# A change to a kernel

A Trainium2 kernel in raw Bass. Each change is traced through the code before it is run; then its result is given, and at the end why.

## The inputs

From the reference program:

~~~python
D_MODEL = 1024
BATCH = 1
SEQ = 512
DEPTH = 1
CHUNK = 64
Q_BLOCK = 128
ROPE_THETA = 10000.0
EPS = 1e-6
GN_EPS = 1e-5
NEG_BIG = -1e30
A_HEADS = 8
A_HEAD_DIM = 64
IDX_HEADS = 8
IDX_DIM = 64
TOPK_MAX = 256
A_WIDTH = A_HEADS * A_HEAD_DIM
R_HEADS = 4
R_QK_DIM = 128
R_V_DIM = 256
R_WIDTH = R_HEADS * R_V_DIM
D_FF = 2816
PLE_DIM = 256
IN_SPLITS = (
    A_HEADS * A_HEAD_DIM,
    A_HEAD_DIM,
    A_HEAD_DIM,
    IDX_HEADS * IDX_DIM,
    IDX_DIM,
    IDX_HEADS,
    R_HEADS * R_QK_DIM,
    R_HEADS * R_QK_DIM,
    R_HEADS * R_V_DIM,
    R_HEADS * R_V_DIM,
    D_MODEL,
    D_MODEL,
)
IN_WIDTH = sum(IN_SPLITS)
N_MIXERS = 4
NORM_EPS = 1e-6
GLA_HEADS = 4
GLA_DK = D_MODEL // 2
GLA_DV = D_MODEL
GLA_RANK = 16
GLA_TAU = 16.0
GLA_CHUNK = 64
GLA_IN = 2 * GLA_DK + 2 * GLA_DV + GLA_RANK
RWKV_HEAD = 64
RWKV_HEADS = D_MODEL // RWKV_HEAD
RWKV_DECAY_RANK = 64
RWKV_A_RANK = 64
RWKV_GATE_RANK = 128
RWKV_GN_EPS = 64e-5
RWKV_SHIFT_MIXES = 6
SB_HEADS = 16
def setup_inputs(seed=0):
    out = dict(first_inputs(seed))
    for name, value in second_inputs(seed + 1).items():
        if name != "x":
            out[name + "_2"] = value
    return out
def setup_inputs(seed=0):
    import zlib
    import numpy as np
    out = dict(_drawn_inputs(seed))
    spreads = {}
    factors = {'ffn1_norm': 3.48,
     'ret_gn': 4.979,
     'ffn2_norm': 3.613,
     'ple_norm': 31.231,
     'l0_gla_out_norm_2': 5.097,
     'l0_norm2_2': 4.155,
     'l0_ffn_conv_b_2': 4.284,
     'final_norm_2': 8.376}
    for name, (base, spread) in spreads.items():
        noise = np.random.default_rng([zlib.crc32(name.encode()), seed]).standard_normal(out[name].shape)
        drawn = base * np.exp(spread * noise) if base else spread * noise
        out[name] = jnp.asarray(drawn.astype(out[name].dtype))
    for name, factor in factors.items():
        out[name] = (out[name] * factor).astype(out[name].dtype)
    return out
~~~

## The kernel

This version passes the check below. Parts that the changes do not touch are left out, as marked.

~~~python
from contextlib import ExitStack
import numpy as np
import concourse.bass as bass
from concourse import mybir
F32 = mybir.dt.float32
F32R = mybir.dt.float32r
I32 = mybir.dt.int32
ALU = mybir.AluOpType
ACT = mybir.ActivationFunctionType
AX_X = mybir.AxisListType.X
P = 128
S = 512
NT = S // P
D = 1024
KD = D // P
FF = 2816
KF = FF // P
CHUNK = 64
TOPK = min(256, S // 4)
TOPK_STEPS = 8
A_HEADS, A_DIM = 8, 64
AVW = A_DIM + A_HEADS
R_HEADS, R_QK, R_V = 4, 128, 256
G_HEADS, G_DK, G_DV, G_RANK, G_TAU = 4, 128, 256, 16, 16.0
# ... lines 25 to 29 left out
RING = 4
BANKS = 4
SLAB = 8 * P
# ... lines 33 to 43 left out
NCOLS = sum(n for _, n in VECTORS)
C_ID, C_MASK, C_INV_A, C_INV_R, C_SGN_A, C_SGN_R, NCONST = 0, P, P + CHUNK, P + CHUNK + 1, P + CHUNK + 2, P + CHUNK + 3, P + CHUNK + 4
# ... lines 46 to 110 left out
        self.first = {}
    def up(self, name):
        self.first[name] = (self.slabs, self.tiles)
# ... lines 114 to 119 left out
        self.first[name] = (self.slabs, self.tiles)
# ... lines 121 to 130 left out
        self.first[name] = (self.slabs, self.tiles)
# ... lines 132 to 139 left out
def layer_program(nc, A, out):
# ... lines 141 to 151 left out
    with ExitStack() as ctx:
        def sb(name, shape, dt=F32, on=ctx):
            return on.enter_context(nc.sbuf_tensor(name, shape, dt))
        def sem(name):
            return ctx.enter_context(nc.semaphore(name))
        w_raw = sb("w_raw", [P, RING, SLAB])
        w_hi = sb("w_hi", [P, RING, SLAB], F32R)
        w_lo = sb("w_lo", [P, RING, SLAB], F32R)
        h = sb("h", [P, KD, S])
        u_hi = sb("u_hi", [P, KD, S], F32R)
        u_lo = sb("u_lo", [P, KD, S], F32R)
        tmp = sb("tmp", [P, 6, S])
        side = sb("side", [P, 2, S])
        ssum = sb("ssum", [P, S])
        rstd = sb("rstd", [P, S])
        ones = sb("ones", [P, P])
        cols = sb("cols", [P, NCOLS])
        consts = sb("consts", [P, NCONST])
# ... lines 170 to 172 left out
        gate_t, up_t, sq = tmp[:, 0:2, :], tmp[:, 2:4, :], tmp[:, 4:6, :]
# ... lines 174 to 211 left out
        with ExitStack() as region:
# ... lines 213 to 215 left out
            with ExitStack() as inner:
                proj = sb("proj", [P, KD, S], F32, inner)
                p_raw = sb("p_raw", [P, 2, S], F32, inner)
                p_hi = sb("p_hi", [P, 2, S], F32R, inner)
                p_lo = sb("p_lo", [P, 2, S], F32R, inner)
# ... lines 221 to 231 left out
        acc = ctx.enter_context(nc.psum_tensor("acc", [P, BANKS, S], F32))
        aux = ctx.enter_context(nc.psum_tensor("aux", [P, 4, S], F32))
        tok_ms, tok_out = aux[:, 0, 16:24], aux[:, 0, 32:40]
        raw_loaded = [sem(f"raw_loaded{i}") for i in range(RING)]
        x_loaded = [sem(f"x_loaded{i}") for i in range(KD)]
        vec_loaded = sem("vec_loaded")
        consts_loaded = sem("consts_loaded")
# ... lines 239 to 243 left out
        hi_ready = sem("hi_ready")
        lo_ready = sem("lo_ready")
        slab_used = sem("slab_used")
        tile_done = sem("tile_done")
        tile_freed = sem("tile_freed")
        u_hi_ready = sem("u_hi_ready")
        u_ready = sem("u_ready")
        sq_ready = sem("sq_ready")
        sq_added = sem("sq_added")
        stat_done = sem("stat_done")
        ms2_ready = sem("ms2_ready")
        diag_ready = sem("diag_ready")
        rstd_spread = sem("rstd_spread")
# ... lines 257 to 259 left out
        dve_step = sem("dve_step")
# ... lines 261 to 263 left out
        hid_ready = sem("hid_ready")
# ... lines 265 to 300 left out
        plain_copied = sem("plain_copied")
# ... lines 302 to 308 left out
        gke_ready = sem("gke_ready")
        gs_done = sem("gs_done")
        gsc_ready = sem("gsc_ready")
        gkv_done = sem("gkv_done")
        gst_ready = sem("gst_ready")
        go_sq = sem("go_sq")
        gon_ready = sem("gon_ready")
# ... lines 316 to 322 stand in the diff
        for s in MIX:
            if s[0] == "rlo":
                split_steps += [(s, 0), (s, 1)]
            elif s[0] in ("attend", "mg"):
                split_steps += [(s, 0)]
        split_steps += [(("gt", c), 0) for c in range(KD)]
        made_steps = [s for s in split_steps if s[0][0] != "attend"]
# ... lines 330 to 334 left out
        for s in attend_steps:
            pt_base[s] = sum(2 * (t[1] + 1) for t in attend_steps[:attend_steps.index(s)])
        FFNS = 3
        def nth(steps, step):
            return steps.index(step)
# ... lines 340 to 358 left out
        def blk(b):
            return slice(b * P, (b + 1) * P)
# ... lines 361 to 364 left out
        def _(sp):
            def load(n, src):
                if n >= RING:
                    sp.wait_ge(lo_ready, n - RING + 1)
                sp.dma_start(w_raw[:, n % RING, 0:plan.width[n]], src).then_inc(raw_loaded[n % RING], 16)
            def load_up(name, w, first=0):
                n0 = plan.first[name][0]
                with sp.Fori(first // RING, 2 * KF // RING) as i:
                    for j in range(RING):
                        sp.wait_ge(lo_ready, i * RING + (n0 + j - RING + 1))
                        sp.dma_start(w_raw[:, (n0 + j) % RING, :], w[i * RING + j]).then_inc(raw_loaded[(n0 + j) % RING], 16)
            def load_down(name, w):
                n0 = plan.first[name][0]
                with sp.Fori(0, 2) as i:
                    for j in range(4 * DOWN_SLABS):
                        width, at = plan.width[n0 + j], (j % DOWN_SLABS) * SLAB
# ... lines 381 to 395 stand in the diff
            mix_end = plan.first["up2"][0]
            loaded = [mix0]
            def load_mix(upto):
                while loaded[0] < min(upto, mix_end):
                    n = loaded[0]
                    load(n, A["w_avw"] if n == avw else A["w_mix"][n - mix0 - (n > avw)])
                    loaded[0] += 1
            load_mix(mix0 + 3)
            sp.wait_ge(tile_done, plan.first["mix"][1])
            sp.dma_start(dec[:, :], A["decay"][0]).then_inc(dec_loaded, 16)
            for step in MIX:
                n, t = plan.first[step]
                load_mix(n + 6)
                if step[0] in ROPE:
                    z = nth(rope_steps, step)
                    half = 64 if step[0] in ("rq", "rk") else 32
                    sp.wait_ge(tile_freed, t + 1)
                    for g in range(P // half):
                        to, of = g * half, (g ^ 1) * half
                        sp.dma_start(up_t[to:to + half, z % 2, :], gate_t[of:of + half, z % 2, :]).then_inc(swapped[z % 2], 16)
                if step == ("rot", "kk"):
                    sp.wait_ge(rope_ready, 1)
                    for rows in (slice(0, 64), slice(64, 128)):
                        sp.dma_start(ikd[rows, :], wts[0:64, 0:S]).then_inc(keys_copied, 16)
                        sp.dma_start(akd[rows, :], wts[64:128, 0:S]).then_inc(keys_copied, 16)
                if step[0] == "ry" and step[1] + 1 < R_HEADS:
                    sp.wait_ge(rw_ready, NT * (step[1] + 1))
                    sp.dma_start(dec[:, :], A["decay"][step[1] + 1]).then_inc(dec_loaded, 16)
            load_up("up2", A["w_up2"])
# ... lines 425 to 428 left out
            sp.wait_ge(tile_done, plan.first["ple"][1])
            sp.dma_start(p_raw[:, :, :], A["pT"]).then_inc(ple_loaded, 16)
# ... lines 431 to 440 left out
            for c in range(KD):
                sp.wait_ge(out_ready, c + 1)
                sp.dma_start(out[c], h[:, c, :]).then_inc(out_stored, 16)
            sp.wait_ge(out_stored, 16 * KD)
        @block.gpsimd
        def _(pool):
# ... lines 447 to 449 left out
            def lo_part(slot, width, count):
                pool.wait_ge(hi_ready, count)
                pool.tensor_tensor(w_lo[:, slot, 0:width], w_raw[:, slot, 0:width], w_hi[:, slot, 0:width].bitcast(F32),
                                   ALU.subtract).then_inc(lo_ready, 1)
            def lo_run(n0, n1):
                rounds = (n1 - n0) // RING
                if rounds:
                    with pool.Fori(0, rounds) as i:
                        for j in range(RING):
                            lo_part((n0 + j) % RING, SLAB, i * RING + (n0 + j + 1))
                for n in range(n0 + rounds * RING, n1):
                    lo_part(n % RING, SLAB, n + 1)
            def lo_down(n0):
                with pool.Fori(0, 2) as i:
                    for j in range(4 * DOWN_SLABS):
                        lo_part((n0 + j) % RING, plan.width[n0 + j], i * (4 * DOWN_SLABS) + (n0 + j + 1))
            def rotate(of):
# ... lines 467 to 473 left out
                    pool.wait_ge(rs_done, NT * of[1])
                if kind == "aq":
                    pool.wait_ge(idx_scored, A_HEADS * len(index_units))
                pool.tensor_tensor(dst, x, cos, ALU.mult)
                pool.wait_ge(swapped[z % 2], 16 * sum(2 if s[0] in ("rq", "rk") else 4 for s in rope_steps[z % 2:z + 1:2]))
                pool.tensor_tensor(y, y, sin, ALU.mult).then_inc(rotated, 1)
                pool.wait_ge(rotated, z + 1)
# ... lines 481 to 486 stand in the diff
            for step in MIX:
                slabs = PROJECTS.get(step[0], (0, 0))[0]
                while n < plan.first[step][0] + slabs + RING and n < at("up2"):
                    lo_part(n % RING, plan.width[n], n + 1)
                    n += 1
                if step[0] == "rv":
                    for i in range(2):
                        pool.wait_ge(mean_ready, 2 * step[1] + i + 1)
                        part, mean = rv[:, step[1] % 2, 2 * i:2 * i + 2, :], v_mean[:, 4 * (step[1] % 2) + 2 * i:4 * (step[1] % 2) + 2 * i + 2]
                        pool.tensor_tensor(part, part, mean.unsqueeze(2).to_broadcast([P, 2, R_V]), ALU.add).then_inc(rv_ready, 1)
                if step[0] == "rlo":
                    for half in range(2):
                        pool.wait_ge(split_hi, nth(split_steps, (step, half)) + 1)
                        c = 2 * step[1] + half
                        pool.tensor_tensor(yr_lo[:, c, :], y_sq[:, half, :], yr_hi[:, c, :].bitcast(F32), ALU.subtract).then_inc(yr_ready, 1)
# ... lines 502 to 510 left out
        def _(act):
            done = [0]
            def hi_part(slot, width, count, used):
# ... lines 514 to 516 left out
                act.activation(w_hi[:, slot, 0:width], w_raw[:, slot, 0:width], ACT.Copy).then_inc(hi_ready, 1)
            def split_slabs(upto):
                while done[0] < min(upto, N):
                    n = done[0]
                    used = None
                    if n >= RING:
                        kind, count = plan.release[n - RING]
                        used = (tile_done if kind == "tile" else slab_used, count)
                    hi_part(n % RING, plan.width[n], load_count(n), used)
                    done[0] += 1
            def norm_chunk(k, c, gain, tile=None):
                if tile is not None:
                    act.wait_ge(tile_freed, tile + 1)
                if gain is not None:
                    act.activation(u_hi[:, c, :], h[:, c, :], ACT.Copy, scale=gain).then_inc(u_hi_ready, 1)
                e = SQ[k] + c
                if e >= 2:
                    act.wait_ge(sq_added, e - 1)
                act.activation(sq[:, e % 2, :], h[:, c, :], ACT.Square).then_inc(sq_ready, 1)
            def root_tok(stat):
                act.wait_ge(stat_done, stat)
                act.activation(tok_root[:, 0:NT], aux[:, 0, 0:NT], ACT.Sqrt, bias=eps[:, 0:1], scale=1.0 / D).then_inc(root_ready, 1)
            def root(k):
                act.wait_ge(stat_done, k + 1)
                act.activation(sq[:, 1, :], aux[:, 0, :], ACT.Sqrt, bias=eps[:, 0:1], scale=1.0 / D).then_inc(root_ready, 1)
            def ffn_up(f, name):
                n0, t0 = plan.first[name]
                def pair(b, i2, i4, split_a, split_b):
# ... lines 545 to 548 left out
                    act.activation(hid_hi[:, i2 + b, :], up_t[:, b, :], ACT.Copy).then_inc(prod_hi, 1)
# ... lines 550 to 561 left out
            def conv_up(f, name):
                n0, t0 = plan.first[name]
                def conv_col(vector, i2, p, part):
                    return cols[:, bass.ds(i2 + (COL[vector] + part * KF + p), 1)]
                def last_tap(part, dst, i2, p):
                    act.wait_ge(tile_freed, i2 * 2 + (t0 + 2 * p + part + 1))
                    act.activation(dst, (z_gate, z_up)[part][:, 2:2 + S], ACT.Identity, scale=conv_col("conv_w2", i2, p, part),
                                   bias=conv_col("conv_b", i2, p, part)).then_inc(conv_tap, 1)
                def hidden_hi(i2, p):
                    act.wait_ge(prod_ready, i2 + (f * KF + p + 1))
                    act.activation(hid_hi[:, i2 + p, :], conv_v, ACT.Copy).then_inc(prod_hi, 1)
# ... lines 573 to 583 left out
                pair(0, 0, lambda: split_slabs(n0 + RING + 1), lambda: split_slabs(n0 + RING + 2), True)
                rounds = KF // 2 - 1
                with act.Fori(0, rounds) as i:
                    for p in (1, 2):
                        def ahead(j):
                            n = n0 + RING + j
                            hi_part(n % RING, SLAB, i * 16 + load_count(n), (tile_done, i * 4 + (t0 + j + 1)))
                        pair(i * 2, p, lambda: ahead(2 * p), lambda: ahead(2 * p + 1))
                done[0] = n0 + RING + 2 * (2 * rounds + 1)
                pair(0, KF - 1, lambda: split_slabs(n0 + RING + 2 * KF - 1), lambda: split_slabs(n0 + RING + 2 * KF))
                hidden_hi(0, KF - 1)
            def ffn_down(name, k, gain):
                n0, t0 = plan.first[name]
                for m in range(KD):
                    if m < KD - 1:
                        split_slabs(n0 + DOWN_SLABS * (m + 1) + RING)
                    norm_chunk(k, m, gain(m), t0 + m)
                    if name == "down2" and m == KD - 1:
                        split_slabs(plan.first["ple"][0] + 2)
# ... lines 603 to 609 stand in the diff
                        table(m - 1)
            def table(i):
                dst, scale = TABLES[i][2:]
                act.wait_ge(angle_ready, i + 1)
                act.activation(dst, gate_t[:, 1, :], ACT.Sin, scale=1.0 if scale is None else consts[:, scale:scale + 1]).then_inc(table_ready, 1)
            def split_to_hi(step, half, dst, src):
                act.wait_ge(split_in, nth(made_steps, (step, half)) + 1)
# ... lines 617 to 634 stand in the diff
            ffn_down("down1", 1, lambda m: col("mix_norm", m))
            root_tok(2)
            for step in MIX:
                kind = step[0]
                n, t = plan.first[step]
                if kind in GATES:
                    split_slabs(n + PROJECTS[kind][0] + RING)
# ... lines 642 to 649 left out
                elif kind == "index":
                    nk = (step[1] + 1) * P
                    for hd in range(2 * step[2], 2 * step[2] + 2):
# ... lines 653 to 656 left out
                        act.activation(sq[:, j % 2, 0:nk], aux[:, 2 + j % 2, 0:nk], ACT.Relu, scale=A_DIM ** -0.5).then_inc(idx_relu, 1)
# ... lines 658 to 675 left out
                elif kind == "attend":
                    b = step[1]
                    for g in range(2 * (b + 1)):
                        gg = pt_base[step] + g
                        act.wait_ge(pt_done, gg + 1)
                        act.activation(pt[:, gg % 2, :], aux[:, gg % 2, :], ACT.Copy).then_inc(pt_ready, 1)
                    act.wait_ge(tile_freed, t + 1)
                    act.activation(ya_hi[:, :, blk(b)], tmp[:, 0, :].rearrange("p (c q) -> p c q", c=4), ACT.Copy).then_inc(split_hi, 1)
# ... lines 684 to 728 left out
            for step in GLA:
# ... lines 730 to 752 left out
                elif kind == "gsc":
# ... lines 754 to 757 left out
                    act.activation(gket[:, :, :], aux[:, 3, :].rearrange("p (a b) -> p a b", a=NT), ACT.Copy).then_inc(gke_ready, 1)
                elif kind == "gout":
                    r = step[1]
                    for tt in range(NT):
# ... lines 762 to 764 left out
                        act.activation(sq[:, tt % 2, 0:G_DV], go[:, r, tt, :], ACT.Square,
# ... lines 766 to 776 left out
                split_slabs(n + PROJECTS.get(kind, (0, 0))[0] + RING)
            root(9)
            conv_up(2, "up3")
            ffn_down("down3", 6, lambda m: None)
            root(10)
        @block.vector
        def _(dve):
            step_no = [0]
            def link(ins):
                step_no[0] += 1
                ins.then_inc(dve_step, 1)
                dve.wait_ge(dve_step, step_no[0])
            def col(name, c):
                return cols[:, COL[name] + c:COL[name] + c + 1]
            def norm_chunk(k, c, gain):
                if gain is not None:
# ... lines 793 to 809 stand in the diff
            def newton(dst, x, root):
                link(dve.reciprocal(root, root))
                link(dve.tensor_tensor(x, x, root, ALU.mult))
                link(dve.tensor_tensor(x, x, root, ALU.mult))
                link(dve.tensor_scalar(x, x, -0.5, 1.5, ALU.mult, ALU.add))
                return dve.tensor_tensor(dst, x, root, ALU.mult)
            def rstd_of_norm(roots, count):
                dve.wait_ge(root_ready, roots)
                inverse_root(rstd[:, :], aux[:, 0, :], 1.0 / D, NORM_EPS, sq[:, 0, :], sq[:, 1, :]).then_inc(rstd_ready, 1)
                dve.wait_ge(rstd_ready, count)
            def spread_diag(i, tok):
                return dve.tensor_tensor(sq[:, i, :].rearrange("p (a b) -> p a b", a=NT), ident.unsqueeze(1).to_broadcast([P, NT, P]),
                                         tok.unsqueeze(2).to_broadcast([P, NT, P]), ALU.mult)
            def rstd_by_token(roots, count, k):
                dve.wait_ge(root_ready, roots)
                link(inverse_root(tok_out[:, 0:NT], aux[:, 0, 0:NT], 1.0 / D, NORM_EPS, tok_ms[:, 0:NT], tok_root[:, 0:NT]))
                spread_diag(0, tok_out[:, 0:NT]).then_inc(diag_ready, 1)
                dve.tensor_copy(rstd_tok[:, :], tok_out[:, 0:NT])
                dve.wait_ge(rstd_spread, SPREAD.index(k) + 1)
                dve.tensor_copy(rstd[:, :], aux[:, 1, :]).then_inc(rstd_ready, 1)
                dve.wait_ge(rstd_ready, count)
            def ffn_up(f, name):
                t0 = plan.first[name][1]
                with dve.Fori(0, KF // 2) as i:
                    for b in range(2):
                        dve.wait_ge(tile_done, i * 4 + (t0 + 2 * b + 1))
                        dve.tensor_tensor(gate_t[:, b, :], acc[:, (t0 + 2 * b) % BANKS, :], rstd[:, :], ALU.mult).then_inc(tile_freed, 1)
                        dve.wait_ge(tile_done, i * 4 + (t0 + 2 * b + 2))
                        dve.tensor_tensor(up_t[:, b, :], acc[:, (t0 + 2 * b + 1) % BANKS, :], rstd[:, :], ALU.mult).then_inc(tile_freed, 1)
                        dve.wait_ge(gate_act, i * 2 + (GATES_FFN[f] + b + 1))
                        dve.wait_ge(tile_freed, i * 4 + (t0 + 2 * b + 2))
                        dve.tensor_tensor(up_t[:, b, :], gate_t[:, b, :], up_t[:, b, :], ALU.mult).then_inc(prod_ready, 1)
                        dve.wait_ge(prod_hi, i * 2 + (f * KF + b + 1))
                        dve.tensor_tensor(hid_lo[:, i * 2 + b, :], up_t[:, b, :], hid_hi[:, i * 2 + b, :].bitcast(F32),
                                          ALU.subtract).then_inc(hid_ready, 1)
            def conv_up(f, name):
                t0 = plan.first[name][1]
# ... lines 847 to 850 left out
                def evict(part, i2, p):
                    c = 2 * p + part
                    dve.wait_ge(tile_done, i2 * 2 + (t0 + c + 1))
                    if p:
                        dve.wait_ge(conv_done, i2 * 2 + (c - 1))
                    dve.tensor_tensor((z_gate, z_up)[part][:, 2:2 + S], acc[:, (t0 + c) % BANKS, :], rstd[:, :], ALU.mult).then_inc(tile_freed, 1)
                def taps(part, y, i2, p):
                    z, c = (z_gate, z_up)[part], 2 * p + part
                    dve.wait_ge(conv_tap, i2 * 2 + (c + 1))
                    dve.scalar_tensor_tensor(y, z[:, 1:1 + S], conv_col("conv_w1", i2, p, part), y, ALU.mult, ALU.add).then_inc(conv_step, 1)
                    dve.wait_ge(conv_step, i2 * 2 + (c + 1))
                    dve.scalar_tensor_tensor(y, z[:, 0:S], conv_col("conv_w0", i2, p, part), y, ALU.mult, ALU.add).then_inc(conv_done, 1)
                def product(i2, p):
                    dve.wait_ge(gate_act, i2 + (GATES_FFN[f] + p + 1))
                    dve.wait_ge(conv_done, i2 * 2 + (2 * p + 2))
                    if p:
                        dve.wait_ge(hid_ready, i2 + (2 * KF + 2 + p))
                    dve.tensor_tensor(conv_v, y_gate[p % 2], y_up, ALU.mult).then_inc(prod_ready, 1)
                def hidden_lo(i2, p):
                    dve.wait_ge(prod_hi, i2 + (f * KF + p + 1))
                    dve.tensor_tensor(hid_lo[:, i2 + p, :], conv_v, hid_hi[:, i2 + p, :].bitcast(F32), ALU.subtract).then_inc(hid_ready, 1)
# ... lines 872 to 888 left out
            def table(i):
                inv, quarter = TABLES[i][:2]
                angle, turns = gate_t[:, 1, :], rstd[:, :]
                if i == 0:
                    dve.wait_ge(pos_loaded, 16)
                    dve.wait_ge(consts_loaded, 16)
                else:
                    dve.wait_ge(table_ready, i)
                link(dve.tensor_scalar(angle, gate_t[:, 0, :].bitcast(I32), consts[:, inv:inv + 1], None, ALU.mult))
                link(dve.tensor_scalar(turns.bitcast(I32), angle, 1.0 / TWO_PI, quarter, ALU.mult, ALU.add))
                link(dve.tensor_copy(turns, turns.bitcast(I32)))
                for part in (PI_A, PI_B, PI_C):
                    link(dve.scalar_tensor_tensor(angle, turns, -part, angle, ALU.mult, ALU.add))
                link(dve.tensor_scalar(angle, angle, quarter * TWO_PI, PI_MAX, ALU.add, ALU.min))
                dve.tensor_scalar(angle, angle, -PI_MAX, None, ALU.max).then_inc(angle_ready, 1)
            def ffn_down(name, k, gain, half):
                t0 = plan.first[name][1]
                for m in range(KD):
                    dve.wait_ge(tile_done, t0 + m + 1)
                    dve.scalar_tensor_tensor(h[:, m, :], acc[:, (t0 + m) % BANKS, :], half, h[:, m, :],
                                             ALU.mult, ALU.add).then_inc(tile_freed, 1)
                    norm_chunk(k, m, gain(m))
                    if name == "down1" and m < len(TABLES):
                        table(m)
            def lo_part(step, half, dst, src, hi):
                dve.wait_ge(split_hi, nth(split_steps, (step, half)) + 1)
                dve.tensor_tensor(dst, src, hi.bitcast(F32), ALU.subtract).then_inc(split_ready, 1)
            dve.wait_ge(vec_loaded, 16)
            for c in range(KD):
# ... lines 918 to 924 stand in the diff
            dve.wait_ge(table_ready, 4)
            dve.tensor_copy(cos_r[:, :], up_t[:, 0, :])
            link(dve.tensor_copy(sin_r[:, :], up_t[:, 1, :]))
            for step in MIX:
                kind = step[0]
                n, t = plan.first[step]
                bank = acc[:, t % BANKS, :]
                if kind in PROJECTS:
                    dve.wait_ge(tile_done, t + 1)
# ... lines 934 to 940 left out
                elif kind == "rv":
                    v = rv[:, step[1] % 2, :, :]
                    for i in range(2):
                        dve.wait_ge(tile_done, t + i + 1)
                        part = v[:, 2 * i:2 * i + 2, :]
                        dve.tensor_tensor(part, acc[:, (t + i) % BANKS, :].rearrange("p (a b) -> p a b", a=2),
# ... lines 947 to 961 left out
                elif kind == "index":
# ... lines 963 to 965 left out
                    for hd in range(2 * step[2], 2 * step[2] + 2):
# ... lines 967 to 969 left out
                        if hd == 0:
                            dve.tensor_scalar(score, sq[:, j % 2, 0:nk], w, None, ALU.mult).then_inc(idx_added, 1)
                        else:
                            dve.wait_ge(idx_added, j)
                            dve.scalar_tensor_tensor(score, sq[:, j % 2, 0:nk], w, score, ALU.mult, ALU.add).then_inc(idx_added, 1)
# ... lines 975 to 1035 left out
                elif kind == "attend":
# ... lines 1037 to 1039 left out
                    lo_part(step, 0, ya_lo[:, :, blk(b)], tmp[:, 0, :].rearrange("p (c q) -> p c q", c=4), ya_hi[:, :, blk(b)])
                elif kind == "wa":
                    if step[1]:
                        dve.wait_ge(split_ready, nth(lo_steps, (("mg", step[1] - 1), 0)) + 1)
                    for i in range(2):
                        dve.wait_ge(tile_done, t + i + 1)
                        dve.tensor_copy(gate_t[:, i, :], acc[:, (t + i) % BANKS, :]).then_inc(tile_freed, 1)
# ... lines 1047 to 1049 left out
                elif kind == "mg":
# ... lines 1051 to 1055 left out
                    dve.tensor_tensor(x, x, branch_b[m % 4], ALU.add).then_inc(split_in, 1)
                    lo_part(step, 0, mg_lo[:, m, :], x, mg_hi[:, m, :])
                elif kind == "wout":
                    m = step[1]
                    dve.tensor_tensor(h[:, m, :], bank, h[:, m, :], ALU.add).then_inc(tile_freed, 1)
                    norm_chunk(2, m, col("ffn2_norm", m))
            rstd_of_norm(7, 3)
            ffn_up(1, "up2")
            ffn_down("down2", 3, lambda m: col("ple_norm", m), 0.5)
            link(dve.tensor_tensor(small[:, 48:48 + KD], cols[:, COL["final_norm"]:COL["final_norm"] + KD],
                                   cols[:, COL["l0_norm1"]:COL["l0_norm1"] + KD], ALU.mult))
            link(dve.tensor_tensor(gain_sq, cols[:, COL["final_norm"]:COL["final_norm"] + KD],
                                   cols[:, COL["final_norm"]:COL["final_norm"] + KD], ALU.mult))
# ... lines 1069 to 1075 stand in the diff
                gate = aux[:, 2 + m % 2, :]
                link(dve.tensor_tensor(gate, gate, proj[:, m, :], ALU.mult))
                dve.tensor_tensor(h[:, m, :], h[:, m, :], gate, ALU.add).then_inc(h_updated, 1)
            def gla_lo(c):
                dve.wait_ge(u_hi_ready, KD * 4 + c + 1)
                dve.scalar_tensor_tensor(u_lo[:, c, :], h[:, c, :], small[:, 48 + c:49 + c], u_hi[:, c, :].bitcast(F32),
                                         ALU.mult, ALU.subtract).then_inc(u_ready, 1)
            def ple_squares(m):
                dve.wait_ge(sq_ready, SQ[4] + m + 1)
                if m == 0:
                    dve.tensor_copy(aux[:, 0, :], sq[:, 0, :])
                    dve.tensor_scalar(aux[:, 1, :], sq[:, 0, :], gain_sq[:, 0:1], None, ALU.mult).then_inc(sq_added, 1)
                else:
                    dve.wait_ge(sq_added, SQ[4] + m)
                    total, total2 = (ssum[:, :], ssum2) if m == KD - 1 else (aux[:, 0, :], aux[:, 1, :])
                    dve.tensor_tensor(total, aux[:, 0, :], sq[:, m % 2, :], ALU.add)
                    dve.scalar_tensor_tensor(total2, sq[:, m % 2, :], gain_sq[:, m:m + 1], aux[:, 1, :], ALU.mult, ALU.add).then_inc(sq_added, 1)
            for step in PLE_STEPS:
                n, t = plan.first[step]
                if step[0] == "pgate":
# ... lines 1096 to 1099 left out
                    dve.wait_ge(tile_done, t + 1)
                    dve.tensor_tensor(gate_t[:, m % 2, :], acc[:, t % BANKS, :], rstd[:, :], ALU.mult).then_inc(tile_freed, 1)
# ... lines 1102 to 1107 left out
                else:
                    for i in range(4):
                        dve.wait_ge(tile_done, t + i + 1)
                        dve.tensor_copy(proj[:, 4 * step[1] + i, :], acc[:, (t + i) % BANKS, :]).then_inc(tile_freed, 1)
# ... lines 1112 to 1123 left out
            link(dve.tensor_scalar(a_tok, aux[:, 0, 0:NT], 1.0 / D, NORM_EPS, ALU.mult, ALU.add))
            link(dve.tensor_scalar(small[:, 12:12 + NT], a_tok, NORM_EPS, None, ALU.mult))
            dve.scalar_tensor_tensor(x_tok, aux[:, 0, NT:2 * NT], 1.0 / D, small[:, 12:12 + NT], ALU.mult, ALU.add).then_inc(ms2_ready, 1)
            dve.wait_ge(root_ready, 10)
            link(newton(tok_out, tok_ms, tok_root))
            spread_diag(0, tok_out[:, 0:NT])
            spread_diag(1, tok_out[:, NT:2 * NT]).then_inc(diag_ready, 1)
            dve.tensor_copy(rstd_tok[:, :], tok_out[:, 0:NT])
# ... lines 1132 to 1138 stand in the diff
            for step in GLA:
                kind = step[0]
                n, t = plan.first[step]
                bank = acc[:, t % BANKS, :]
                if kind in PROJECTS:
                    dve.wait_ge(tile_done, t + 1)
                if kind == "alow":
                    dve.tensor_tensor(alow_t[0:G_RANK, :], bank[0:G_RANK, :], rstd[0:G_RANK, :], ALU.mult).then_inc(tile_freed, 1)
                elif kind == "alpha":
                    for c in range(G_HEADS):
                        dve.wait_ge(tile_done, t + c + 1)
                        dve.tensor_scalar(gcum[:, c, :], acc[:, (t + c) % BANKS, :], col("b_alpha", c), None, ALU.add).then_inc(tile_freed, 1)
                    dve.memset(gsc[:, :, :], 0.0)
                elif kind == "cum":
                    for c in range(G_HEADS):
                        dve.wait_ge(al_ln, 2 * G_HEADS + c + 1)
                        link(dve.scalar_tensor_tensor(tmp[:, c, :], gcum[:, c, :], 0.0, tmp[:, c, :], ALU.min, ALU.subtract))
                        dve.tensor_tensor_scan(gcum[:, c, :], keep[:, :], tmp[:, c, :], 0.0, ALU.mult, ALU.add).then_inc(al_ready, 1)
# ... lines 1157 to 1161 left out
                elif kind == "gv":
                    for i in range(2):
                        dve.wait_ge(tile_done, t + i + 1)
                        dve.tensor_tensor(gvt[:, step[1] % 2, 2 * i:2 * i + 2, :], acc[:, (t + i) % BANKS, :].rearrange("p (a b) -> p a b", a=2),
                                          rstd_tok[:, 2 * i:2 * i + 2].unsqueeze(2).to_broadcast([P, 2, G_DV]), ALU.mult).then_inc(tile_freed, 1)
                elif kind == "gpre":
# ... lines 1168 to 1170 left out
                    dve.tensor_tensor(up_t[:, 0, :].rearrange("p (n c) -> p n c", c=CHUNK), cum[:, :, CHUNK - 1:CHUNK].to_broadcast([P, S // CHUNK, CHUNK]),
                                      cum, ALU.subtract).then_inc(gd_ready, 1)
# ... lines 1173 to 1233 left out
        def _(pe):
# ... lines 1235 to 1238 left out
            def slabs_ready(n):
                pe.wait_ge(lo_ready, n + 1)
# ... lines 1241 to 1249 left out
            def sums(k):
                pe.wait_ge(sq_added, SQ[k + 1])
                claim(0)
                if k in SPREAD:
                    for i, total in enumerate((ssum, ssum2) if k == 4 else (ssum,)):
                        for tt in range(NT):
                            last = pe.matmul(aux[:, 0, i * NT + tt:i * NT + tt + 1], total[:, blk(tt)], ones[:, 0:1], start=True, stop=True)
                else:
                    last = pe.matmul(aux[:, 0, :], ones[:, :], ssum[:, :], start=True, stop=True)
                last.then_inc(stat_done, 1)
                for bank in range(3):
                    free_when[bank] = (rstd_ready, k + 1)
            def spread(k):
                pe.wait_ge(diag_ready, SPREAD.index(k) + 1)
                for i in range(2 if k == 4 else 1):
                    last = pe.matmul(aux[:, 1 + i, :], ones[:, :], sq[:, i, :], start=True, stop=True)
                last.then_inc(rstd_spread, 1)
            def fm_tile(t, blocks, x_hi, x_lo, ready=None, between=None, used=None):
                o = free_bank(t)
                seen = None
                for k, (n, b) in enumerate(blocks):
                    if n != seen:
                        slabs_ready(n)
                        seen = n
                    if ready is not None:
                        pe.wait_ge(*ready(k))
                    if between is not None and k == 6:
                        between()
                    last = mm3(o, (n % RING, blk(b)), x_hi[:, k, :], x_lo[:, k, :], k == 0, k == len(blocks) - 1)
                    if used is not None and k < KD - 1:
                        last.then_inc(used, 1)
                last.then_inc(tile_done, 1)
            def token_tiles(t, n, width, per_tile, per_slab, between=None):
                for i in range(NT // per_tile):
                    free_bank(t + i)
                    for tt in range(i * per_tile, (i + 1) * per_tile):
                        if between is not None and tt in between:
                            between[tt]()
                        o = acc[:, (t + i) % BANKS, (tt % per_tile) * width:(tt % per_tile + 1) * width]
                        for k in range(KD):
                            slot = (n + k // per_slab) % RING
                            columns = slice((k % per_slab) * width, (k % per_slab + 1) * width)
                            slabs_ready(n + k // per_slab)
                            pe.matmul(o, u_lo[:, k, blk(tt)], w_hi[:, slot, columns], start=k == 0, stop=False)
# ... lines 1294 to 1304 stand in the diff
                        pe.wait_ge(lo_ready, i * RING + (n0 + j + 1))
                        pe.wait_ge(tile_freed, i * RING + (t0 + j - BANKS + 1))
                        for b in range(KD):
                            last = mm3(acc[:, (t0 + j) % BANKS, :], ((n0 + j) % RING, blk(b)), u_hi[:, b, :], u_lo[:, b, :], b == 0, b == KD - 1)
                        last.then_inc(tile_done, 1)
            def ffn_down(f, name):
                n0, t0 = plan.first[name]
                with pe.Fori(0, 2) as i:
                    for m in range(4):
                        o = acc[:, (t0 + m) % BANKS, :]
                        pe.wait_ge(tile_freed, i * 4 + (t0 + m - BANKS + 1))
                        for k in range(KF):
                            j = DOWN_SLABS * m + k // 8
                            if k % 8 == 0:
                                pe.wait_ge(lo_ready, i * (4 * DOWN_SLABS) + (n0 + j + 1))
                            if k == 0 or k >= KF - 4:
                                pe.wait_ge(hid_ready, HIDDEN[f] - KF + max(k + 1, KF - 4))
                            last = mm3(o, ((n0 + j) % RING, blk(k % 8)), hid_hi[:, k, :], hid_lo[:, k, :], k == 0, k == KF - 1)
                            if k % 8 == 7:
                                last.then_inc(slab_used, 1)
                        last.then_inc(tile_done, 1)
# ... lines 1326 to 1329 left out
            for step in MIX:
# ... lines 1331 to 1335 left out
                elif kind == "avw":
                    o = free_bank(t)
                    slabs_ready(n)
                    for k in range(KD):
                        if k == 6:
                            spread(1)
                        last = mm3(o[0:AVW, :], (n % RING, slice(k * AVW, (k + 1) * AVW)), u_hi[:, k, :], u_lo[:, k, :], k == 0, k == KD - 1)
                    last.then_inc(tile_done, 1)
                elif kind == "avt":
                    pe.wait_ge(tile_freed, plan.first[("avw",)][1] + 1)
                    pe.wait_ge(consts_loaded, 16)
                    claim(3)
                    for tt in range(NT):
                        last = pe.transpose(aux[:, 3, tt * AVW:(tt + 1) * AVW], y_sq[0:AVW, 0, blk(tt)], ident[0:AVW, 0:AVW])
                    last.then_inc(avt_done, 1)
# ... lines 1351 to 1374 left out
                elif kind == "ry":
# ... lines 1376 to 1379 left out
                    for jt in range(NT):
                        pe.wait_ge(rw_ready, NT * r + jt + 1)
                        nq = S - jt * P
                        for half in range(2):
                            last = pe.matmul(aux[:, half, jt * P:S], rv[:, r % 2, jt, blk(half)], wts[:, wts_at[jt]:wts_at[jt] + nq],
# ... lines 1385 to 1404 left out
                elif kind == "attend":
# ... lines 1406 to 1408 left out
                    def turn(g):
# ... lines 1410 to 1413 left out
                        for i in range(4):
                            last = pe.transpose(aux[:, (base + g) % 2, blk(i)], probs_of(b, 2 * i + parity)[:, blk(kt)], ident)
# ... lines 1416 to 1419 left out
                    for g, (parity, kt) in enumerate(groups):
# ... lines 1421 to 1423 left out
                        last = pe.matmul(o[64 * parity:64 * parity + 64, :], avt[:, kt, 0:A_DIM], pt[:, (base + g) % 2, :],
# ... lines 1425 to 1449 left out
            for step in GLA:
                kind = step[0]
                n, t = plan.first[step]
                if kind == "alow":
                    o = free_bank(t)
                    slabs_ready(n)
                    for k in range(KD):
                        pe.wait_ge(u_ready, KD * 4 + k + 1)
                        last = mm3(o[0:G_RANK, :], (n % RING, slice(k * G_RANK, (k + 1) * G_RANK)), u_hi[:, k, :], u_lo[:, k, :], k == 0, k == KD - 1)
# ... lines 1459 to 1469 left out
                elif kind == "gsc":
# ... lines 1471 to 1473 left out
                    for tt in range(NT):
                        last = pe.transpose(aux[:, 3, blk(tt)], up_t[:, 1, blk(tt)], ident)
# ... lines 1476 to 1478 left out
                    for tt in range(NT):
                        for e in range(2):
                            tok = slice(tt * P + e * CHUNK, tt * P + (e + 1) * CHUNK)
                            last = pe.matmul(aux[e * CHUNK:(e + 1) * CHUNK, 2, tt * CHUNK:(tt + 1) * CHUNK], gki[:, tok], gqd[:, tok], start=True, stop=True)
# ... lines 1483 to 1495 left out
                elif kind == "gout":
                    r = step[1]
                    pe.wait_ge(gsc_ready, r + 1)
                    for tt in range(NT):
# ... lines 1500 to 1502 left out
                        last = pe.matmul(o, gsc[:, tt, :], gvt[:, r % 2, tt, :], start=True, stop=True)
                        for e in range(2):
                            c = 2 * tt + e
                            if c:
                                pe.wait_ge(gst_ready, 7 * r + c)
                                last = pe.matmul(o[e * CHUNK:(e + 1) * CHUNK, :], gqd[:, c * CHUNK:(c + 1) * CHUNK], gst[:, c - 1, :],
# ... lines 1509 to 1511 left out
                elif kind == "gt":
# ... lines 1513 to 1515 left out
                    for tt in range(NT):
                        last = pe.transpose(aux[:, 2 + c % 2, blk(tt)], go[:, c // 2, tt, blk(c % 2)], ident)
# ... lines 1518 to 1535 left out
def _shape_constants():
    consts = np.zeros((P, NCONST), np.float32)
# ... lines 1538 to 1550 left out
def kernel(**inputs):
# ... lines 1552 to 1554 left out
    consts, decay = _shape_constants()
# ... lines 1556 to 1593 left out
    vectors = {"ffn1_norm": a["ffn1_norm"], "mix_norm": a["mix_norm"], "ret_gn": a["ret_gn"], "ffn2_norm": a["ffn2_norm"],
# ... lines 1595 to 1619 left out
    feeds, A = {}, {}
    for name, v in arrays.items():
        v = np.ascontiguousarray(v)
        feeds[f"in_{name}"] = v
        A[name] = nc.dram_tensor(f"in_{name}", v.shape, mybir.dt.from_np(v.dtype), kind="ExternalInput").ap()
# ... lines 1625 to 1628 left out
~~~

## The check

Each version is built for the chip and then run in the instruction-level simulator with its race detector on. The run must end, and the outputs must be finite and agree with the reference within bounds. A version can fail by a data race, a semaphore race, a deadlock, NaN or inf, wrong values, a read of memory that it has not written, or a refusal by the build. The simulator fills memory that was never written with NaN and refuses most reads of bytes that still belong to an earlier tile.

## Change 1, to the kernel above

~~~diff
--- before.py
+++ after.py
@@ -316,7 +316,8 @@
         gt_done = sem("gt_done")
         branch_b = [gated_b[:, :], side[:, 0, :], side[:, 1, :], ssum[:, :]]
         SQ = [0, 8, 16, 24, 32, 40, 48, 56]
-        SPREAD = [1, 3, 4]
+        TAIL_APART = 0
+        SPREAD = [0, 1, 3, 4]
         rope_steps = [s for s in MIX if s[0] in ROPE]
         gate_steps = [s[1:] if s[0] == "gate" else s for s in MIX + PLE_STEPS + GLA if s[0] in ("rg", "gate", "pgate", "gr")]
         split_steps = []
@@ -381,15 +382,14 @@
                         sp.wait_ge(lo_ready, i * (4 * DOWN_SLABS) + (n0 + j - RING + 1))
                         sp.dma_start(w_raw[:, (n0 + j) % RING, 0:width],
                                      w[i * 4 + j // DOWN_SLABS][:, at:at + width]).then_inc(raw_loaded[(n0 + j) % RING], 16)
+            sp.dma_start(cols[:, :], A["vectors"]).then_inc(vec_loaded, 16)
             load(0, A["w_up1"][0])
-            sp.dma_start(cols[:, :], A["vectors"]).then_inc(vec_loaded, 16)
-            for c in range(KD):
-                sp.dma_start(h[:, c, :], A["xT"][c]).then_inc(x_loaded[c], 16)
-                if c == 3:
-                    load(1, A["w_up1"][1])
+            sp.wait_ge(x_loaded[1], 16)
+            load(1, A["w_up1"][1])
+            sp.dma_start(consts[:, :], A["consts"]).then_inc(consts_loaded, 16)
+            sp.wait_ge(x_loaded[5], 16)
             for n in range(2, RING):
                 load(n, A["w_up1"][n])
-            sp.dma_start(consts[:, :], A["consts"]).then_inc(consts_loaded, 16)
             load_up("up1", A["w_up1"], RING)
             load_down("down1", A["w_down1"])
             mix0, avw = plan.first["mix"][0], plan.first[("avw",)][0]
@@ -481,6 +481,7 @@
                 pool.tensor_tensor(dst, dst, y, ALU.add).then_inc(rope_ready, 1)
             def at(name):
                 return plan.first[name][0]
+            pool.wait_ge(u_ready, 4)
             lo_run(0, at("down1"))
             lo_down(at("down1"))
             n = at("mix")
@@ -603,7 +604,7 @@
                         act.wait_ge(ple_loaded, 16)
                         for c in range(2):
                             act.activation(p_hi[:, c, :], p_raw[:, c, :], ACT.Copy).then_inc(p_split, 1)
-                            act.activation(aux[:, 2 + c, :], p_raw[:, c, :], ACT.Copy).then_inc(plain_copied, 1)
+                            act.activation(aux[:, 1 + c, :], p_raw[:, c, :], ACT.Copy).then_inc(plain_copied, 1)
                     if m == KD - 1:
                         split_slabs(n0 + DOWN_SLABS * (m + 1) + RING)
                     if name == "down1" and 1 <= m <= len(TABLES):
@@ -617,18 +618,21 @@
                 act.activation(dst, src, ACT.Copy).then_inc(split_hi, 1)
             def col(name, c):
                 return cols[:, COL[name] + c:COL[name] + c + 1]
+            for c in range(KD):
+                act.dma_start(h[:, c, :], A["xT"][c]).then_inc(x_loaded[c], 16)
             split_slabs(1)
             act.wait_ge(vec_loaded, 16)
             for c in range(KD):
                 act.wait_ge(x_loaded[c], 16)
                 act.activation(u_hi[:, c, :], h[:, c, :], ACT.Copy, scale=col("ffn1_norm", c)).then_inc(u_hi_ready, 1)
-            split_slabs(2)
+                if c == 1:
+                    split_slabs(2)
             for c in range(KD):
                 norm_chunk(0, c, None)
-                if c in (3, 7):
+                if c in (1, 4):
                     split_slabs(3 + c // 4)
             act.wait_ge(consts_set, 3)
-            root(0)
+            root_tok(1)
             ffn_up(0, "up1")
             act.wait_ge(hid_ready, KF)
             act.dma_start(gate_t[:, 0, :].bitcast(I32), A["positions"]).then_inc(pos_loaded, 16)
@@ -793,17 +797,17 @@
                     u_lo_chunk(k, c, gain)
                 e = SQ[k] + c
                 dve.wait_ge(sq_ready, e + 1)
-                add_squares(ssum, e, c == 0)
+                add_squares(e, c == 0, e + 1 == SQ[k + 1] - TAIL_APART * (k == 6))
             def u_lo_chunk(k, c, gain):
                 dve.wait_ge(u_hi_ready, KD * k + c + 1)
                 dve.scalar_tensor_tensor(u_lo[:, c, :], h[:, c, :], gain, u_hi[:, c, :].bitcast(F32),
                                          ALU.mult, ALU.subtract).then_inc(u_ready, 1)
-            def add_squares(total, e, first):
+            def add_squares(e, first, last):
                 if first:
-                    dve.tensor_copy(total[:, :], sq[:, e % 2, :]).then_inc(sq_added, 1)
+                    dve.tensor_copy(aux[:, 3, :], sq[:, e % 2, :]).then_inc(sq_added, 1)
                 else:
                     dve.wait_ge(sq_added, e)
-                    dve.tensor_tensor(total[:, :], total[:, :], sq[:, e % 2, :], ALU.add).then_inc(sq_added, 1)
+                    dve.tensor_tensor(ssum[:, :] if last else aux[:, 3, :], aux[:, 3, :], sq[:, e % 2, :], ALU.add).then_inc(sq_added, 1)
             def inverse_root(dst, ms, scale, epsilon, x, root):
                 link(dve.tensor_scalar(x, ms, scale, epsilon, ALU.mult, ALU.add))
                 return newton(dst, x, root)
@@ -918,7 +922,8 @@
                 u_lo_chunk(0, c, col("ffn1_norm", c))
             for c in range(KD):
                 norm_chunk(0, c, None)
-            rstd_of_norm(1, 1)
+            dve.wait_ge(consts_loaded, 16)
+            rstd_by_token(1, 1, 0)
             ffn_up(0, "up1")
             ffn_down("down1", 1, lambda m: col("mix_norm", m), 0.5)
             rstd_by_token(2, 2, 1)
@@ -1069,7 +1074,7 @@
             for c in range(2):
                 dve.wait_ge(p_split, c + 1)
                 dve.wait_ge(plain_copied, c + 1)
-                dve.tensor_tensor(p_lo[:, c, :], aux[:, 2 + c, :], p_hi[:, c, :].bitcast(F32), ALU.subtract).then_inc(hid_ready, 1)
+                dve.tensor_tensor(p_lo[:, c, :], aux[:, 1 + c, :], p_hi[:, c, :].bitcast(F32), ALU.subtract).then_inc(hid_ready, 1)
             rstd_by_token(8, 4, 3)
             def ple_add(m):
                 dve.wait_ge(gate_act, gates_before(("pgate", m)) + 1)
@@ -1132,7 +1137,7 @@
             keep = ssum
             link(dve.memset(keep[:, :], 1.0))
             link(dve.memset(keep[:, 0:S:CHUNK], 0.0))
-            dve.wait_ge(rstd_spread, 3)
+            dve.wait_ge(rstd_spread, SPREAD.index(4) + 1)
             link(dve.tensor_copy(rstd[:, :], aux[:, 1, :]))
             dve.tensor_copy(gres, aux[:, 2, :]).then_inc(rstd_ready, 1)
             dve.wait_ge(rstd_ready, 5)
@@ -1294,11 +1299,42 @@
                             pe.matmul(o, u_hi[:, k, blk(tt)], w_lo[:, slot, columns], start=False, stop=False)
                             last = pe.matmul(o, u_hi[:, k, blk(tt)], w_hi[:, slot, columns], start=False, stop=k == KD - 1)
                     last.then_inc(tile_done, 1)
+            def first_tiles():
+                def high(t, c):
+                    pe.matmul(acc[:, t, :], w_hi[:, t, blk(c)], u_hi[:, c, :], start=c == 0, stop=False)
+                def low_x(t, c):
+                    pe.matmul(acc[:, t, :], w_hi[:, t, blk(c)], u_lo[:, c, :], start=False, stop=False)
+                def low_w(t, c):
+                    return pe.matmul(acc[:, t, :], w_lo[:, t, blk(c)], u_hi[:, c, :], start=False, stop=c == KD - 1)
+                pe.wait_ge(hi_ready, 1)
+                for c in range(KD):
+                    pe.wait_ge(u_hi_ready, c + 1)
+                    high(0, c)
+                    pe.wait_ge(u_ready, c + 1)
+                    low_x(0, c)
+                    if c == 4:
+                        pe.wait_ge(hi_ready, 2)
+                    if c >= 4:
+                        high(1, 2 * (c - 4))
+                        high(1, 2 * (c - 4) + 1)
+                slabs_ready(0)
+                for c in range(KD):
+                    last = low_w(0, c)
+                last.then_inc(tile_done, 1)
+                for c in range(KD):
+                    low_x(1, c)
+                slabs_ready(1)
+                for c in range(KD):
+                    last = low_w(1, c)
+                last.then_inc(tile_done, 1)
             def ffn_up(k, name):
                 n0, t0 = plan.first[name]
-                for j in range(RING):
-                    fm_tile(t0 + j, [(n0 + j, b) for b in range(KD)], u_hi, u_lo, (lambda c: (u_ready, KD * k + c + 1)) if j == 0 else None)
-                    if j == (1 if k == 0 else 0):
+                if k == 0:
+                    first_tiles()
+                for j in range(2 if k == 0 else 0, RING):
+                    fm_tile(t0 + j, [(n0 + j, b) for b in range(KD)], u_hi, u_lo, (lambda c: (u_ready, KD * k + c + 1)) if j == 0 else None,
+                            (lambda: spread(0)) if k == 0 and j == 3 else None)
+                    if j == (2 if k == 0 else 0):
                         sums(k)
                 with pe.Fori(1, 2 * KF // RING) as i:
                     for j in range(RING):
~~~

### Trace

1. The diff in order.
- `SPREAD` becomes `[0, 1, 3, 4]`, and `TAIL_APART = 0` is new.
- SP loads `cols` first, then slab 0. Slab 1 and `consts` follow `x_loaded[1]`, slabs 2 and 3 follow `x_loaded[5]`. The `h` loads leave SP.
- Pool gains `wait_ge(u_ready, 4)`.
- The plain copies of `p_raw` move from aux banks 2, 3 to 1, 2, and the DVE read moves with them.
- ACT issues the eight `h` loads, splits slabs 1 to 3 earlier, and calls `root_tok(1)`.
- DVE keeps running squares in aux bank 3, writing `ssum` only at the last chunk.
- DVE norm 0 uses `rstd_by_token(1, 1, 0)` after `consts_loaded`.
- The literal 3 for `rstd_spread` becomes `SPREAD.index(4) + 1`.
- PE gets `first_tiles`, `sums(0)` after tile 2, and `spread(0)` inside tile 3.

2. Start-up cycle? SP issues `cols` and slab 0 without a wait, then stands at `x_loaded[1] >= 16`. ACT issues all `h` DMAs before its first wait. Both SP waits are therefore met by DMAs that need nothing from SP. ACT's `split_slabs(1)` needs slab 0. At c=1 `split_slabs(2)` needs slab 1, issued after `x_loaded[1]`. Each `x_loaded[c]` has one DMA and full count 16, the value the Trainium skill's DMA page requires. No loop of waits forms.

3. Pool: `u_ready >= 4` needs four DVE `u_lo_chunk` calls, which need `vec_loaded`, `x_loaded` and `u_hi_ready` 1 to 4. ACT reaches u_hi chunk 3 after slabs 0 and 1 are split, and neither split waits on Pool because n < RING. SP's slab 4 load waits `lo_ready >= 1`, but nothing in the first eight chunks needs slab 4. Pool's left-out opening lines stand before the added wait and keep their order.

4. Split counts: in the norm loop `c in (1, 4)` gives 3 + 0 = 3 and 3 + 1 = 4. So `done[0]` is 4 before `ffn_up`, as it was with (3, 7). Then `ffn_up` continues from slab 4.

5. `first_tiles` by hand. c=0: `u_hi_ready >= 1`, high(0,0) with start, `u_ready >= 1`, low_x(0,0). c=3: the same on bank 0. c=4: `hi_ready >= 2`, then high(1,0) with start and high(1,1). c=5: columns 2, 3. c=7: columns 6, 7, with `u_hi_ready` at 8. Are any products missing? Tile 0 gets 8 high, 8 low_x, 8 low_w; tile 1 gets the same. Those are the three terms visible in `token_tiles`. Does the interleaving disturb accumulation? The PSUM page says a first matmul clears bits only in its own 2 KiB bank, and acc banks 0 and 1 differ. Both starts occur once.

6. Are the weights ready and not reused early? High parts are covered by `hi_ready` 1 and 2. Low parts are covered by `slabs_ready(0)` and `slabs_ready(1)`, which wait `lo_ready` 1 and 2. `tile_done` rises to 1 after every use of slab 0, because tile 0 has no later matmul. It rises to 2 after slab 1's last use. Slab 4 and 5 overwrites are released by those counts. Up1 is first in the plan, so t0 = n0 = 0, which matches the literal slots. Tiles 2 and 3 pass `ready=None`, but PE has already waited for all eight chunks.

7. The rstd chain for norm 0. After tile 2, PE runs `sums(0)`: `sq_added >= 8`, then four one-column matmuls into aux[:, 0, 0:4], then `stat_done` 1. ACT's `root_tok(1)` reads exactly those four columns and raises `root_ready` to 1, after the `consts_set` wait for eps. DVE computes `tok_out`, writes `sq[:, 0, :]`, and raises `diag_ready` to 1. PE, at k=6 of tile 3, waits 1 and writes aux bank 1. DVE waits `rstd_spread` 1 and copies. Can tile 3 stall before k=6? It needs `lo_ready >= 4`. ACT splits slab 3 before `root_tok`, and Pool depends on no tile there. Tile 4 needs `tile_freed`, but PE passes `spread(0)` first. The chain ends.

8. `ident` is new this early: it lies in `consts`, and `dve.wait_ge(consts_loaded, 16)` precedes the read. `sq[:, 0, :]` is next squared into by ACT at down1, after `tile_freed` of later tiles, which follow `rstd_ready`. PE's read is finished by then. `rstd_tok` is rewritten at norm 1.

9. Spread counters: norm 1 is now count 2, norm 3 is 3, norm 4 is 4. Both PE and DVE use `SPREAD.index(k) + 1`, and the one literal was changed to give 4. The order of diag increments is 0, 1, 3, 4, so the counts agree.

10. Running squares in bank 3. First, e=0: `tensor_copy` into aux 3. Middle, e=4: waits `sq_added` 4, reads aux 3 and `sq[:, 0, :]`, writes aux 3. Last, e=7: 8 == SQ[1], so it writes `ssum`. For k=5, e=47 gives 48 == SQ[6]; for k=6, e=55 gives 56 == SQ[7]. Each instruction has one PSUM tensor input, within the PSUM page's limit, and the output is 4-byte. Norm 4 has its own `ple_squares` and still ends in `ssum`.

11. Who else holds bank 3 then? Norm 0: nobody. Norm 1: `avt` transposes follow `sums(1)`, which waited `sq_added` 16. Norm 2: `index` ACT reads of aux 3 are consumed by DVE long before `wout`. Norm 3: the plain copies used bank 3, and the diff moves them to 1 and 2. Norm 5: the `gt` transposes use aux 3, and their splitting precedes the output projection. The lines showing that projection are left out, but DVE's lo part follows the hi split. Norm 6: conv tiles use acc.

12. Moved plain copies in banks 1 and 2: could `spread(3)` overwrite bank 1 before `p_lo` reads it? It waits for `diag_ready` 3, which DVE raises only in `rstd_by_token(8, 4, 3)`, placed after both reads and several linked steps. Norm 2 uses only aux 0 for its rstd. Bank 2 is then taken by gates after `tile_freed` of `pgate`.

13. Callers of `add_squares` with the old signature could sit only in left-out lines; the printed caller is updated.

14. The riskiest new access is the running sum in aux bank 3 beside the p copies. It closes with `aux[:, 1 + c, :]` and with `sq_added` before `sums`. The early PE reads close with `hi_ready`, `u_hi_ready` and `u_ready`. No fault emerges, so the forecast is a pass, with the left-out lines as remaining doubt.

Verdict before the run: it passes the check (chance of passing: 85 in 100).

### Result

The version passed the check. It also gave the right result on a Trainium2 chip.

## Why change 1 passed

A near version failed with a data race:

~~~text
PsumBankConflict: PSUM bank conflict (core 0): DVE READ(aux) and the earlier PE WRITE(aux) both use PSUM bank 5, partitions 0-31, and nothing orders them: the earlier instruction is PE instruction #5613 and engine DVE is only synchronized with PE instructions through #5564.
Prior Instruction I-9284 :  PE Matmult wait:S[diag_ready]>=4 out=[dt.float32@aux_set+512:[[2048, 128], [1, 512]]] in=[dt.float32@tmp_set+2048:[[3072, 128], [1, 512]], dt.float32@ones_set:[[128, 128], [1, 128]]] start_tensor_calc=True stop_tensor_calc=True tile_size=(128, 128) tile_position=(0, 0) 
[cut]
~~~

From that version to this one:

~~~diff
--- before.py
+++ after.py
@@ -317,4 +317,5 @@
         branch_b = [gated_b[:, :], side[:, 0, :], side[:, 1, :], ssum[:, :]]
         SQ = [0, 8, 16, 24, 32, 40, 48, 56]
+        TAIL_APART = 0
         SPREAD = [0, 1, 3, 4]
         rope_steps = [s for s in MIX if s[0] in ROPE]
@@ -481,4 +482,5 @@
             def at(name):
                 return plan.first[name][0]
+            pool.wait_ge(u_ready, 4)
             lo_run(0, at("down1"))
             lo_down(at("down1"))
@@ -796,5 +798,5 @@
                 e = SQ[k] + c
                 dve.wait_ge(sq_ready, e + 1)
-                add_squares(e, c == 0, e + 1 == SQ[k + 1] - (k == 6))
+                add_squares(e, c == 0, e + 1 == SQ[k + 1] - TAIL_APART * (k == 6))
             def u_lo_chunk(k, c, gain):
                 dve.wait_ge(u_hi_ready, KD * k + c + 1)
@@ -1136,5 +1138,5 @@
             link(dve.memset(keep[:, :], 1.0))
             link(dve.memset(keep[:, 0:S:CHUNK], 0.0))
-            dve.wait_ge(rstd_spread, 3)
+            dve.wait_ge(rstd_spread, SPREAD.index(4) + 1)
             link(dve.tensor_copy(rstd[:, :], aux[:, 1, :]))
             dve.tensor_copy(gres, aux[:, 2, :]).then_inc(rstd_ready, 1)
~~~

The change puts norm 0 at the front of `SPREAD`, so every later position rises by one. The easiest place to break was the literal wait before DVE copies `aux[:, 1, :]` into `rstd` and `aux[:, 2, :]` into `gres`. With `[1, 3, 4]`, norm 4's `spread` was the third increment of `rstd_spread`. With `[0, 1, 3, 4]` it is the fourth. `dve.wait_ge(rstd_spread, SPREAD.index(4) + 1)` now waits for 4. That increment sits on the last matmul of `spread(4)`, so it covers both banks.

The near version kept `dve.wait_ge(rstd_spread, 3)`, which `spread(3)` already meets. Its message shows a PE matmult waiting on `diag_ready` >= 4 and writing `aux_set+512`. That is `spread(4)` writing aux bank 1, which is PSUM bank 5 after the four banks of `acc`. DVE was ordered only through PE #5564, while the writer was #5613. The message does not print the DVE instruction; it is likely the copy of `aux[:, 1, :]`.

The deciding rule, that a wait must count the increment of the actual producer or one that covers it, comes from the code. The message and the Trainium skill's PSUM page both treat unordered use of one bank by two engines as a conflict.

The trace in hindsight. The forecast was right. Step 9 decided it: it recounted norms 1, 3 and 4 as 2, 3 and 4 and saw the literal become 4. It did not say that an unchanged 3 would race, and step 14 ranked bank 3 as riskier.

Step 10 is false in "Each instruction has one PSUM tensor input": the first, `tensor_copy(aux[:, 3, :], sq[:, e % 2, :])`, has none; the others have one. The limit of one still holds.

Steps 3, 11 and 13 rested partly on left-out lines: Pool's opening, the output projection after `gt`, and other callers of `add_squares`. The pass settles those doubts for the simulator, and the chip run gave the right result.

To carry over. When an entry is inserted into a list whose positions give semaphore counts, recount every wait on that semaphore, literal ones included, and confirm that each still names its own producer's increment.
